# A change to a kernel

A Trainium2 kernel in raw Bass. Each change is traced through the code before it is run; then its result is given, and at the end why.

## The inputs

From the reference program:

~~~python
D_MODEL = 1024
BATCH = 1
SEQ = 512
DEPTH = 1
ROPE_THETA = 500000.0
NORM_EPS = 1e-6
BLOCK_Q = 128
MLA_HEADS = 8
MLA_NOPE_DIM = 64
MLA_ROPE_DIM = 32
MLA_QK_DIM = MLA_NOPE_DIM + MLA_ROPE_DIM
MLA_V_DIM = 64
MLA_Q_RANK = 384
MLA_KV_RANK = 256
MLA_WIDTH = MLA_HEADS * MLA_V_DIM
DIFF_HEADS = 4
DIFF_HEAD_DIM = 64
DIFF_V_DIM = 2 * DIFF_HEAD_DIM
DIFF_ROT_DIM = DIFF_HEAD_DIM // 4
DIFF_QK_WIDTH = DIFF_HEADS * 2 * DIFF_HEAD_DIM
DIFF_WIDTH = DIFF_HEADS * DIFF_V_DIM
N_BRANCHES = 2
IN_SIZES = (MLA_Q_RANK, MLA_KV_RANK, MLA_ROPE_DIM, DIFF_QK_WIDTH, DIFF_QK_WIDTH, DIFF_WIDTH, N_BRANCHES * D_MODEL)
IN_WIDTH = MLA_Q_RANK + MLA_KV_RANK + MLA_ROPE_DIM + 2 * DIFF_QK_WIDTH + DIFF_WIDTH + N_BRANCHES * D_MODEL
FFN_HIDDEN = ((-(-8 * D_MODEL // 3) + 255) // 256) * 256
CHUNK = 64
EPS = 1e-6
ATT_HEADS = 16
ATT_KV_HEADS = 2
HEAD_DIM = 64
ATT_GROUP = ATT_HEADS // ATT_KV_HEADS
ATT_WIDTH = ATT_HEADS * HEAD_DIM
KV_WIDTH = ATT_KV_HEADS * HEAD_DIM
def setup_inputs(seed=0):
    out = dict(first_inputs(seed))
    for name, value in second_inputs(seed + 1).items():
        if name != "x":
            out[name + "_2"] = value
    return out
def setup_inputs(seed=0):
    import zlib
    import numpy as np
    out = dict(_drawn_inputs(seed))
    spreads = {}
    factors = {'norm_mix_g': 3.063,
     'b_gate': 3.195,
     'mla_q_norm_g': 8.0,
     'mla_kv_norm_g': 8.0,
     'diff_lambda_k1': 8.0,
     'diff_lambda_q2': 8.0,
     'diff_subln_g': 6.647,
     'norm_ffn_g': 3.972,
     'norm_final_g': 2.842,
     'norm_g_2': 3.021,
     'b_merge_2': 24.562,
     'att_sinks_2': 64.0,
     'sg_b_2': 2.905,
     'sg_ln_g_2': 8.0,
     'sg_ln_b_2': 29.666}
    for name, (base, spread) in spreads.items():
        noise = np.random.default_rng([zlib.crc32(name.encode()), seed]).standard_normal(out[name].shape)
        drawn = base * np.exp(spread * noise) if base else spread * noise
        out[name] = __import__('jax').numpy.asarray(drawn.astype(out[name].dtype))
    for name, factor in factors.items():
        out[name] = (out[name] * factor).astype(out[name].dtype)
    return out
~~~

## The kernel

This version passes the check below. Parts that the changes do not touch are left out, as marked.

~~~python
import math
from contextlib import ExitStack
import concourse.bass as bass
from concourse import mybir
ALU = mybir.AluOpType
ACT = mybir.ActivationFunctionType
AX = mybir.AxisListType
F32 = mybir.dt.float32
F32R = mybir.dt.float32r
I32 = mybir.dt.int32
P = 128
S = 512
# ... lines 13 to 17 left out
NEG = -1e30
MH, MN, MR, MV = 8, 64, 32, 64
# ... lines 20 to 22 left out
DH, DD, DV = 4, 64, 128
# ... lines 24 to 26 left out
AH, AG, AD = 16, 2, 64
CHUNK = 64
# ... lines 29 to 69 left out
LAG = 3
# ... lines 71 to 91 left out
MLA_STEPS = 4 * MH + LAG
MLA_STREAM = Stream(U0["dk"], [48] * 4, [0, 0, 2] + [(5, 4, 2, 4)[p % 4] for p in range(3, 4 * MH)] + [5] * LAG)
SPLIT_AT = {14: 0, 20: 1, 27: 2, MLA_STEPS: 3}
DIFF_STEPS = 4 * DH + LAG + 4
DIFF_STREAM = Stream(U0["gate_m"] + 1, [24, 48, 24, 48, 24, 48, 24, 48],
                     [2] * 4 * DH + [4] * LAG + [5, 5, 5, 0])
WIN_PIECES = 32
WIN_STEPS = WIN_PIECES + LAG + 2
# ... lines 100 to 111 left out
def build(nc, A):
    with ExitStack() as ctx:
        def sem(name):
            return ctx.enter_context(nc.semaphore(name))
        def sems(names):
            return [sem(n) for n in names.split()]
        def keep(name, shape, dt=F32):
            return ctx.enter_context(nc.sbuf_tensor(name, shape, dt))
        def overlay(*tensors):
            with ExitStack() as sub:
                return [sub.enter_context(nc.sbuf_tensor(n, s, d)) for n, s, d in tensors]
# ... lines 123 to 128 left out
        ident_r = keep("ident_r", [P, P], F32R)
        causal_r = keep("causal_r", [P, P], F32R)
        window_r = keep("window_r", [P, 2, 2 * P], F32R)
        col, hcol = keep("col", [P, 64]), keep("hcol", [P, 64])
        assert NCOLS <= 64
        small = keep("small", [P, 384])
# ... lines 135 to 159 left out
        with ExitStack() as b2:
            def b2keep(name, shape, dt=F32):
                return b2.enter_context(nc.sbuf_tensor(name, shape, dt))
            def b2share(*tensors):
                with ExitStack() as sub:
                    return [sub.enter_context(nc.sbuf_tensor(n, s, d)) for n, s, d in tensors]
# ... lines 166 to 168 left out
            q_split, k_hi, k_lo, v2, prob2, pt2, a_tok = b2share(
                ("q_split", [P, AH, S], F32R), ("k_hi", [P, AG, S], F32R), ("k_lo", [P, AG, S], F32R),
                ("v2", [P, TT, P], F32), ("prob2", [P, 4, S], F32), ("pt2", [P, 2, S], F32), ("a_tok", [P, 2, S], F32))
# ... lines 172 to 180 left out
        ps_s = ctx.enter_context(nc.psum_tensor("ps_s", [P, 2, S], F32))
        ps_t = ctx.enter_context(nc.psum_tensor("ps_t", [P, S], F32))
        ps_o = ctx.enter_context(nc.psum_tensor("ps_o", [P, S], F32))
        def gain(row, k):
            return gain2[:, k:k + 1] if row == "norm_g_2" else col[:, ROW0[row] + k:ROW0[row] + k + 1]
        def side_bank(k):
            return (ps_s[:, 0, :], ps_s[:, 1, :], ps_t[:, :], ps_o[:, :])[k % 4]
# ... lines 188 to 197 left out
        dsink, esink, den2, rden2 = cut(8), cut(8), cut(8), cut(8)
# ... lines 199 to 217 left out
        dve_chain, act_chain, pool_chain = sems("dve_chain act_chain pool_chain")
# ... lines 219 to 240 left out
        (win_s_full, win_max_made, win_exp_made, win_t_full, win_pt_made, win_pv_done, z_tanh, sink_diff,
         sink_exp, a_kept, a_turned, a_gated, at_hi_made, at_lo_made) = sems(
            "win_s_full win_max_made win_exp_made win_t_full win_pt_made win_pv_done z_tanh sink_diff sink_exp "
            "a_kept a_turned a_gated at_hi_made at_lo_made")
# ... lines 245 to 310 left out
        def _(sp):
# ... lines 312 to 335 left out
            sp.dma_start(pos_i[:, :], A["positions"].broadcast_to([P, S])).then_inc(pos_landed, 16)
            straight(1)
            for i, name in enumerate(("diff_lambda_q1", "diff_lambda_k1", "diff_lambda_q2", "diff_lambda_k2")):
                sp.dma_start(lamv[:, i, :], A[name].broadcast_to([P, DD])).then_inc(lam_landed, 16)
            sp.dma_start(sinkb, A["att_sinks_2"].broadcast_to([P, AH])).then_inc(sink_landed, 16)
# ... lines 341 to 368 left out
            sp.dma_start(gf_b[:, :], A["norm_final_g"].rearrange("(a d) -> a d", a=1).broadcast_to([P, D])
# ... lines 370 to 372 left out
            for u in range(U0["q2"], NU):
                if u == U0["za"] + 1:
                    sp.dma_start(wg_in[:, :, :], A["sg_w_2"].rearrange("a g i j -> i (a g) j")).then_inc(wg_landed, 16)
                if u == U0["u2"] + 2:
                    sp.wait_ge(win_pv_done, WIN_PIECES)
                    sp.wait_ge(a_turned, 8)
                    sp.dma_start(sgb_b[:, :, :].rearrange("p g i -> p (g i)"),
                                 A["sg_b_2"].rearrange("a g i -> a (g i)").broadcast_to([P, D])
                                 ).then_inc(sgb_landed, 16)
                    sp.dma_start(lng_b[:, :], A["sg_ln_g_2"].broadcast_to([P, D])).then_inc(ln_landed, 16)
                    sp.dma_start(lnb_b[:, :], A["sg_ln_b_2"].broadcast_to([P, D])).then_inc(ln_landed, 16)
                if u == U0["wo"]:
                    sp.wait_ge(vs_normed, TT)
                    sp.dma_start(lng_b[:, :], A["final_g_2"].rearrange("(a d) -> a d", a=1).broadcast_to([P, D])
# ... lines 387 to 399 left out
        def _(pool):
# ... lines 401 to 408 left out
            pool.affine_select(out=tmp[:, 0, 0:P], in_=tmp[:, 0, 0:P], compare_op=ALU.is_ge, fill=NEG, base=0,
                               pattern=[[-1, P]], channel_multiplier=1).then_inc(consts_made, 1)
            wv = tmp[:, 1, :].rearrange("p (e n) -> p e n", e=2)
            for e in range(2):
                pool.wait_ge(consts_made, 2 * e + 1)
                pool.memset(wv[CHUNK:P, e, 0:CHUNK], NEG).then_inc(consts_made, 1)
                pool.wait_ge(consts_made, 2 * e + 2)
                pool.memset(wv[0:CHUNK, e, 2 * P - CHUNK:2 * P], NEG).then_inc(consts_made, 1)
# ... lines 417 to 453 left out
        def _(act):
# ... lines 455 to 506 left out
            def diff_q_hi(hd):
                act.wait_ge(d_roped, DH + hd + 1)
                for e in range(2):
                    rr = slice(e * DD, e * DD + DD)
# ... lines 511 to 537 left out
            for k in range(1, 4):
                cc = slice(512 * k, 512 * k + 512)
# ... lines 540 to 600 left out
            NP = 4 * MH
            for p in range(MLA_STEPS + 3):
                if p > LAG and (p - LAG - 1) % 4 == 3 and p - LAG - 1 < NP:
                    h = (p - LAG - 1) // 4
                    rr = slice((h % 2) * MV, (h % 2) * MV + MV)
                    act.wait_ge(pv_done, p - LAG)
                    nc.scalar.activation(om_hi[rr, h // 2, :], ps_o[rr, :], ACT.Copy).then_inc(o_hi_made, 1)
                if LAG <= p < NP + LAG:
                    q = p - LAG
# ... lines 610 to 614 left out
                if p < NP:
# ... lines 616 to 619 left out
                    nc.scalar.activation(prob[:, p % 4, 0:n], ps_s[:, p % 2, 0:n], ACT.Exp,
# ... lines 621 to 638 left out
            NP = 4 * DH
            for p in range(DIFF_STEPS + 1):
                hd, r = (p - LAG - 4) // 4, (p - LAG - 4) % 4
                if 0 <= hd < DH and r == 0:
# ... lines 643 to 646 left out
                    for t in range(TT):
                        c = 4 * (hd % 2) + t
                        nc.scalar.activation(o_sb[:, t * P:(t + 1) * P], ps_o[:, t * P:(t + 1) * P], ACT.Copy,
# ... lines 650 to 655 left out
                if LAG <= p < NP + LAG:
                    q = p - LAG
# ... lines 658 to 662 left out
                if p < NP:
                    n = P * (p % 4 + 1)
                    for e, out in enumerate((prob[:, p % 4, 0:n], p2[:, p % 2, 0:n])):
# ... lines 666 to 672 left out
                        nc.scalar.activation(out, ps_s[:, e, 0:n], ACT.Exp, bias=nmax[:, b:b + 1],
# ... lines 674 to 769 left out
            for i in range(4):
                if i:
                    hi(uq2 + i + 2)
                for m in range(2):
                    n = 2 * i + m
                    act.wait_ge(q2_roped, n + 1)
                    for e in range(2):
                        rr = slice(e * AD, e * AD + AD)
# ... lines 778 to 787 left out
            for g in range(AG):
                for e in range(2):
                    nc.scalar.activation(k_hi[e * AD:e * AD + AD, g, :], kv[g * AD:g * AD + AD, 1, :], ACT.Copy
# ... lines 791 to 797 left out
            NP = WIN_PIECES
            for p in range(WIN_STEPS + 1):
                if LAG <= p < NP + LAG:
                    q = p - LAG
                    act.wait_ge(win_t_full, q + 1)
                    if q >= 2:
                        act.wait_ge(win_pv_done, q - 1)
# ... lines 805 to 810 left out
                if p < NP:
                    b = p // 8
                    act.wait_ge(win_max_made, p + 1)
                    if p >= 4:
                        act.wait_ge(win_t_full, p - 3)
                    for e in range(2):
                        j0 = 0 if b else P
                        j = 16 * (b % 2) + window_head(p % 8, e)
                        nc.scalar.activation(prob2[:, p % 4, e * 256 + j0:e * 256 + 256],
                                             ps_s[:, p % 2, e * 256 + j0:e * 256 + 256], ACT.Exp,
                                             bias=nm2[:, j:j + 1], accum_out=rs2[:, j:j + 1]
                                             ).then_inc(win_exp_made, 1)
                if p >= 1 and (p - 1) % 4 == 3 and p - 1 < NP:
# ... lines 824 to 891 left out
        def _(dve):
            V = nc.vector
            chain = [0]
            def link(ins):
                chain[0] += 1
                ins.then_inc(dve_chain, 1)
                return chain[0]
            def after(n):
                dve.wait_ge(dve_chain, n)
# ... lines 901 to 964 left out
            link(V.tensor_copy(ident_r[:, :], ident[:, :]))
            dve.wait_ge(consts_made, 5)
            link(V.tensor_copy(causal_r[:, :], tmp[:, 0, 0:P]))
            after(link(V.tensor_copy(window_r[:, :, :], tmp[:, 1, :].rearrange("p (e n) -> p e n", e=2))))
# ... lines 969 to 974 left out
            for t in range(TT):
# ... lines 976 to 981 left out
                tb = slice(t * P, (t + 1) * P)
# ... lines 983 to 985 left out
            for k in range(1, 4):
                dve.wait_ge(norm_hi, k + 1)
                cc = slice(512 * k, 512 * k + 512)
# ... lines 989 to 1033 left out
            V.tensor_copy(xr_b[:, :], ps_o[:, :]).then_inc(xr_spread, 1)
            after(link(V.tensor_copy(col[:, 8:NCOLS], ps_s[:, 0, 8:NCOLS])))
            link(V.tensor_tensor(gain2, col[:, ROW0["norm_g_2"]:ROW0["norm_g_2"] + KD], ps_s[:, 0, NCOLS:NROWS], ALU.mult))
# ... lines 1037 to 1063 left out
            rr = slice(MN, MQ)
# ... lines 1065 to 1117 left out
            def diff_q_lo(hd):
                for e in range(2):
                    rr, other = slice(e * DD, e * DD + DD), slice((1 - e) * DD, (1 - e) * DD + DD)
# ... lines 1121 to 1127 left out
            NP = 4 * MH
            for p in range(MLA_STEPS + 3):
                if p < NP:
# ... lines 1131 to 1135 left out
                    V.tensor_reduce(nmax[:, b:b + 1], ps_s[:, p % 2, 0:n], AX.X, ALU.max, negate=True
                                    ).then_inc(max_made, 1)
                if p > LAG and (p - LAG - 1) % 4 == 3 and p - LAG - 1 < NP:
                    h = (p - LAG - 1) // 4
                    rr = slice((h % 2) * MV, (h % 2) * MV + MV)
                    dve.wait_ge(o_hi_made, h + 1)
                    V.tensor_tensor(om_lo[rr, h // 2, :], ps_o[rr, :], om_hi[rr, h // 2, :].bitcast(F32), ALU.subtract
                                    ).then_inc(o_free, 1)
                if 1 <= p <= NP:
# ... lines 1145 to 1183 left out
            NP = 4 * DH
            for p in range(DIFF_STEPS + 1):
                hd, r = (p - LAG - 4) // 4, (p - LAG - 4) % 4
# ... lines 1187 to 1192 left out
                if p < NP:
                    n = P * (p % 4 + 1)
                    for e in range(2):
# ... lines 1196 to 1199 left out
                        V.tensor_reduce(nmax[:, b:b + 1], ps_s[:, e, 0:n], AX.X, ALU.max, negate=True
                                        ).then_inc(diff_max_made, 1)
                if 1 <= p <= NP:
# ... lines 1203 to 1285 left out
            after(link(V.tensor_copy(xr_b[:, :], ps_o[:, :])))
# ... lines 1287 to 1316 left out
            def down_rows(n):
                for t in range(TT):
                    u, cc = ud + 6 * n + 5, slice(512 * n, 512 * n + 512)
# ... lines 1320 to 1334 left out
                        norm_lo_chunk("norm_g_2", 2 * KD, k)
            for k in range(4, KD):
                norm_lo_chunk("norm_g_2", 2 * KD, k)
            lo(U0["q2"] + 1)
            dve.wait_ge(down_squared, 16)
            add_parts(2)
            after(link(V.tensor_scalar(var[:, 0:4], ssq[:, 0:4], 1.0 / D, EPS, ALU.mult, ALU.add)))
            after(link(V.tensor_scalar(var[:, 4:8], var[:, 0:4], EPS, None, ALU.mult)))
            after(link(V.scalar_tensor_tensor(out=var[:, 4:8], in0=ssq[:, 4:8], scalar=1.0 / D, in1=var[:, 4:8],
                                              op0=ALU.mult, op1=ALU.add)))
            rsqrt_of(8, made=3)
            lo(U0["q2"] + 2)
            dve.wait_ge(xr_turned, 3)
            after(link(V.tensor_copy(xr_b[:, :], ps_o[:, :])))
            dve.wait_ge(sincos_made, 3)
            for i in range(2):
                link(V.tensor_tensor(rope2[:, i, :], rope2[:, i, :], xr_b[:, :], ALU.mult))
            after(chain[0])
            def q_rests(n):
                for e in range(2):
                    rr, other = slice(e * AD, e * AD + AD), slice((1 - e) * AD, (1 - e) * AD + AD)
                    dve.wait_ge(q2_hi_made, 2 * n + e + 1)
                    V.tensor_tensor(q_split[other, 2 * n + e, :], prob2[rr, n % 2, :],
                                    q_split[rr, 2 * n + e, :].bitcast(F32), ALU.subtract).then_inc(q2_lo_made, 1)
            dve.wait_ge(norm_turned, 3 * KD)
            for i in range(4):
                u = U0["q2"] + i
                if i:
                    lo(u + 2)
                for m in range(2):
                    n = 2 * i + m
                    if n >= 2:
                        dve.wait_ge(q2_lo_made, 2 * (n - 1))
                    rope_bank(u, m, prob2[:, m, :], rope2, swap8, AD ** -0.5, q2_roped, n + 1)
                    if n:
                        q_rests(n - 1)
            u = U0["kv2"]
            rope_bank(u, 0, kv[:, 1, :], rope2, swap8, 1.0, k_roped, 1)
            q_rests(7)
            def normed(dst, u, m):
                V.tensor_tensor(dst, bank(u, m), xr_b[:, :], ALU.mult).then_inc(bank_free, 1)
            normed(kv[:, 0, :], u, 1)
            def z_bank(m, n):
                dve.wait_ge(z_tanh, n + 1)
                V.scalar_tensor_tensor(out=gu[:, n, :], in0=tmp[:, m, :], scalar=1.0, in1=gu[:, n, :], op0=ALU.add,
                                       op1=ALU.mult).then_inc(z_gated, 1)
            for i in range(4):
                u = U0["za"] + i
                lo(u + 1)
                if i == 0:
                    dve.wait_ge(v_turned, 1)
                    V.tensor_copy(v2[:, :, :], ps_t[:, :].rearrange("p (t n) -> p t n", t=TT)).then_inc(v2_made, 1)
                    for g in range(AG):
                        dve.wait_ge(k_hi_made, 2 * g + 2)
                        for e in range(2):
                            V.tensor_tensor(k_lo[e * AD:e * AD + AD, g, :], kv[g * AD:g * AD + AD, 1, :],
                                            k_hi[g * AD:g * AD + AD, g, :].bitcast(F32), ALU.subtract
                                            ).then_inc(k_lo_made, 1)
                V.scalar_tensor_tensor(out=res[:, i, :], in0=res[:, i, :], scalar=rstd[:, i:i + 1], in1=gf_b[:, :],
                                       op0=ALU.mult, op1=ALU.mult).then_inc(x3_made, 1)
                for m in range(2):
                    normed(gz[:, 2 * i + m, :], u, m)
                if i == 3:
                    dve.wait_ge(x3_made, TT)
                    for hb in range(2):
                        dve.wait_ge(wg_turned, hb + 1)
                        link(V.tensor_copy(wg_t[:, 4 * hb:4 * hb + 4, :],
                                           (ps_t, ps_o)[hb][:, :].rearrange("p (g n) -> p g n", g=4)))
                    after(chain[0])
                    V.memset(wg_t[CHUNK:P, :, 0:CHUNK], 0.0).then_inc(wg_made, 1)
            NP = WIN_PIECES
            dve.wait_ge(sink_landed, 16)
            after(link(V.tensor_scalar(nsinkb, sinkb, -1.0, None, ALU.mult)))
            for p in range(WIN_STEPS + 2):
                if p >= LAG + 2 and (p - LAG - 2) % 4 == 3 and p - LAG - 2 < NP:
                    g8 = (p - LAG - 2) // 4
                    b, c0 = g8 // 2, 4 * (g8 % 2)
                    dve.wait_ge(a_turned, g8 + 1)
                    if g8 == 0:
                        dve.wait_ge(za_made, KD)
# ... lines 1415 to 1420 stand in the diff
                    j = 16 * (b % 2) + h
# ... lines 1422 to 1427 stand in the diff
                if p >= 1 and (p - 1) % 4 == 3 and p - 1 < NP:
                    g8 = (p - 1) // 4
# ... lines 1430 to 1435 stand in the diff
                    g8 = (p - LAG) // 4
                    jj = 16 * (g8 // 2 % 2) + 8 * (g8 % 2)
# ... lines 1438 to 1449 stand in the diff
                    normed(gu[:, 2 * (u - U0["zs"]) + m, :], u, m)
                for h in range(2):
                    for u in WIN_STREAM.started(p - 3 - h):
                        lo_half(u + 1, h)
            for i in range(4):
                u = U0["u2"] + i
                lo(u + 1)
                for m in range(2):
                    dve.wait_ge(z_gated, KD) if i == 0 else dve.wait_ge(u_gated, 2 * i + m - 1)
                    normed(tmp[:, m, :], u, m)
                for m in range(2):
                    c = 2 * i + m
                    dve.wait_ge(gelu_made, c + 1)
                    V.scalar_tensor_tensor(out=gu[:, c, :], in0=tmp[:, m, :], scalar=0.5, in1=gu[:, c, :],
                                           op0=ALU.mult, op1=ALU.mult).then_inc(u_gated, 1)
                for c in (2 * i, 2 * i + 1):
                    dve.wait_ge(at_hi_made, c + 1)
                    V.tensor_tensor(at_lo[:, c, :], gz[:, c, :], at_hi[:, c, :].bitcast(F32), ALU.subtract
                                    ).then_inc(at_lo_made, 1)
            for i in range(4):
                u = U0["vs"] + i
                lo(u + 1)
                for t in range(TT if i % 2 else 0):
                    n = 4 * (i // 2) + t
                    dve.wait_ge(gelu_made, 8 + n + 1)
                    V.tensor_reduce(vsum[:, n:n + 1], vs[:, t, 512 * (i // 2):512 * (i // 2) + 512], AX.X, ALU.add
                                    ).then_inc(bank_free, 1)
            dve.wait_ge(bank_free, freed(U0["ga"] - 1, 3))
            after(link(V.tensor_reduce(mean, vsum[:, 0:8].rearrange("p (i t) -> p t i", i=2), AX.X, ALU.add)))
            after(link(V.tensor_scalar(mean, mean, 1.0 / D, None, ALU.mult)))
            V.tensor_scalar(nmean, mean, -1.0, None, ALU.mult).then_inc(vs_summed, 1)
            lo(U0["ga"] + 1)
            def layer_norm(t):
                c0 = link(V.tensor_scalar(vs[:, t, :], vs[:, t, :], mean[:, t:t + 1], rstd[:, t:t + 1], ALU.subtract,
                                          ALU.mult))
                after(c0)
                after(link(V.tensor_tensor(vs[:, t, :], vs[:, t, :], lng_b[:, :], ALU.mult)))
                V.tensor_tensor(vs[:, t, :], vs[:, t, :], lnb_b[:, :], ALU.add).then_inc(vs_normed, 1)
            dve.wait_ge(vs_squared, TT)
            rsqrt(TT, 1.0 / D)
            dve.wait_ge(ln_landed, 32)
            for i in range(4):
                u = U0["ga"] + i
                if i:
                    lo(u + 1)
                layer_norm(i)
                dve.wait_ge(at_lo_made, KD)
                for m in range(2):
                    normed(gz[:, 2 * i + m, :], u, m)
            for i in range(4):
                u = U0["att"] + i
                lo(u + 1)
                for m in range(2):
                    c = 2 * i + m
                    dve.wait_ge(sig_made, c + 1)
                    V.tensor_tensor(gz[:, c, :], bank(u, m), gz[:, c, :], ALU.mult).then_inc(bank_free, 1)
            dve.wait_ge(sgb_landed, 16)
            for g in range(8):
                if g % 2 == 0:
                    lo(U0["gs"] + g // 2 + 1)
                dve.wait_ge(mix_full, g + 1)
                tb = tmp[:, g % 2, :]
                if g >= 2:
                    dve.wait_ge(sg_lo_made, g - 1)
                after(link(V.tensor_tensor(tb.rearrange("p (b n) -> p b n", b=TT),
                                           side_bank(g).rearrange("p (b n) -> p b n", b=TT),
                                           sgb_b[:, g:g + 1, :].broadcast_to([P, TT, P]), ALU.add)))
                V.tensor_tensor(tb, tb, gu[:, g, :], ALU.mult).then_inc(mix_gated, 1)
                dve.wait_ge(sg_hi_made, g + 1)
                V.tensor_tensor(at_lo[:, g, :], tb, at_hi[:, g, :].bitcast(F32), ALU.subtract).then_inc(sg_lo_made, 1)
                normed(gu[:, g, :], U0["gs"] + g // 2, g % 2)
            for i in range(4):
                u = U0["sgo"] + i
                lo(u + 1)
                for m in range(2):
                    c = 2 * i + m
                    dve.wait_ge(sig_made, KD + c + 1)
                    V.tensor_tensor(gu[:, c, :], bank(u, m), gu[:, c, :], ALU.mult).then_inc(bank_free, 1)
                    dve.wait_ge(bank_free, freed(u, m))
                    V.tensor_tensor(gu[:, c, :], gu[:, c, :], gz[:, c, :], ALU.add).then_inc(y_sum, 1)
# ... lines 1530 to 1532 left out
            for i in range(4):
# ... lines 1534 to 1538 left out
                for t in range(TT if i % 2 else 0):
                    cc = slice(512 * (i // 2), 512 * (i // 2) + 512)
# ... lines 1541 to 1547 left out
        def _(pe):
            T = nc.tensor
# ... lines 1550 to 1556 left out
            def unit(u, s, bank_slot, due, kind, k, w, acts, a=0, b=None, chunk_waits=None, w_by_chunk=False,
# ... lines 1558 to 1570 left out
                for i, n in enumerate(order):
# ... lines 1572 to 1582 left out
                    if kind == "F":
                        ins = T.matmul(ps_mm[:, 2 * bank_slot + m, :], wt[:, kk, m * P:(m + 1) * P],
                                       acts[ap][:, kk, :], start=(r == 0), stop=(r == per - 1),
                                       skip_group_check=chunk_waits is not None)
                    else:
                        tt, r2 = r // (3 * k), r % (3 * k)
                        t = 2 * m + tt
                        ins = T.matmul(ps_mm[:, 2 * bank_slot + m, tt * w:(tt + 1) * w],
# ... lines 1591 to 1596 left out
            def wide_unit(u, acts, chunk_waits=None, w_by_chunk=False, token_done=None):
# ... lines 1598 to 1609 left out
                for t, kk in order:
# ... lines 1611 to 1615 left out
                    for n, (wp, ap) in enumerate(PASSES):
                        ins = T.matmul(ps_mm[:, (2 * (g % 2) + t) % 4, :], acts[ap][:, k0 + kk, t * P:(t + 1) * P],
# ... lines 1618 to 1634 left out
            def keep_warm(n):
                for _ in range(n):
                    T.matmul(ps_o[:, :], ident_r[:, :], window_r[:, :, :].rearrange("p e n -> p (e n)"),
                             start=True, stop=True)
            def turn_chunks(src, n, base):
                for t in range(TT):
                    for done, count in scaled_when(t, n, norm_scaled, norm_scaled_act):
                        pe.wait_ge(done, count)
                    for k in range(4):
                        ins = T.transpose(side_bank(k)[:, t * P:(t + 1) * P], src[:, t, k * P:(k + 1) * P],
# ... lines 1645 to 1647 left out
                for k in range(4, KD):
                    pe.wait_ge(norm_lo, base + k - 3)
                    for t in range(TT):
                        ins = T.transpose(side_bank(k)[:, t * P:(t + 1) * P], src[:, t, k * P:(k + 1) * P], ident[:, :])
# ... lines 1652 to 1655 left out
            T.transpose(ps_mm[:, 3, 0:8], rows[0:8, :], ident[0:8, 0:8]).then_inc(cols_turned, 1)
            def turn_x(t, k):
                out = side_bank(k)[:, t * P:(t + 1) * P] if k else ps_mm[:, t, 0:P]
                return T.transpose(out, x_in[:, t, k * P:(k + 1) * P], ident[:, :])
            def first_products(t, kk):
                for n, (wp, ap) in enumerate(PASSES):
                    ins = T.matmul(ps_mm[:, t, :], acts_x[ap][:, kk, t * P:(t + 1) * P],
# ... lines 1663 to 1688 left out
            T.transpose(ps_s[:, 0, 0:NROWS], rows[0:NROWS, :], ident[0:NROWS, 0:NROWS])
            pe.wait_ge(rstd_made, 1)
            for t in range(TT):
                ins = T.transpose(ps_o[:, t * P:(t + 1) * P], rstd[:, 12 + t:13 + t].broadcast_to([P, P]), ident[:, :])
            ins.then_inc(xr_turned, 1)
            straight(2, "T", acts_x)
            wide_unit(U0["dv"], acts_x)
            pe.wait_ge(lat_scaled, 2 * TT)
            for i in range(6):
                if i >= 4:
                    pe.wait_ge(lat_lo, i - 3)
                for t in range(TT):
                    if i < 5:
                        ins = T.transpose(side_bank(i)[:, t * P:(t + 1) * P], lat[:, t, i * P:(i + 1) * P], ident[:, :])
                    else:
                        ins = T.transpose(side_bank(i)[0:MQ, t * P:(t + 1) * P], lat[:, t, LAT - MQ:LAT], ident[:, :])
# ... lines 1705 to 1716 left out
            NP = 4 * MH
            for p in range(MLA_STEPS):
                if p < NP:
# ... lines 1720 to 1725 left out
                    sb_ = ps_s[:, p % 2, :]
                    T.matmul(sb_[:, 0:n], qm[0:MQ, h, t * P:(t + 1) * P], km[0:MQ, h, 0:n], start=True, stop=False)
                    T.matmul(sb_[:, n - P:n], ident_r[:, :], causal_r[:, :], start=False, stop=True
                             ).then_inc(s_full, 1)
                q = p - LAG
                if q >= 0:
# ... lines 1732 to 1735 left out
                    for j in range(t + 1):
                        ins = T.transpose(ps_t[:, j * P:(j + 1) * P], prob[:, q % 4, j * P:(j + 1) * P], ident[:, :])
                    ins.then_inc(t_full, 1)
                stream(MLA_STREAM, p, lambda u: acts_x)
                if q >= 0:
# ... lines 1741 to 1746 left out
                    hh = slice((h // 2) * 2 * MV, (h // 2 + 1) * 2 * MV)
                    for j in range(t + 1):
                        ins = T.matmul(ps_o[:, t * P:(t + 1) * P], vm[:, j, hh],
# ... lines 1750 to 1755 left out
            NP = 4 * DH
            for p in range(DIFF_STEPS):
                if p < NP:
                    h, t = p // 4, p % 4
                    n = P * (t + 1)
                    for e in range(2):
# ... lines 1762 to 1766 left out
                        for k in (kd_hi, kd_lo):
                            T.matmul(ps_s[:, e, 0:n], qd[:, 2 * h + e, t * P:(t + 1) * P], k[:, 2 * h + e, 0:n],
                                     start=(k is kd_hi), stop=False)
                        T.matmul(ps_s[:, e, n - P:n], ident_r[:, :], causal_r[:, :], start=False, stop=True
                                 ).then_inc(diff_s_full, 1)
                q = p - LAG
                turned = 7 <= q < NP and (q - 7) % 4 == 0
# ... lines 1774 to 1776 left out
                if 0 <= q < NP:
# ... lines 1778 to 1783 left out
                    for j in range(t + 1):
                        ins = T.transpose(ps_t[:, j * P:(j + 1) * P], prob[:, q % 4, j * P:(j + 1) * P], ident[:, :])
                    ins.then_inc(diff_t_full, 1)
                stream(DIFF_STREAM, p, streamed, (0.5, 1) if turned else (0, 1))
                if 0 <= q < NP:
# ... lines 1789 to 1792 left out
                    for j in range(t + 1):
                        ins = T.matmul(ps_o[:, t * P:(t + 1) * P], pt[:, q % 2, j * P:(j + 1) * P],
                                       dv[:, j, h * DV:(h + 1) * DV], start=(j == 0), stop=(j == t))
                    ins.then_inc(diff_pv_done, 1)
                if q >= 6 and (q - 6) % 4 == 0:
                    hd = (q - 6) // 4
                    pe.wait_ge(o_scaled, 4 * hd + 4)
                    pe.wait_ge(diff_pt_made, min(q + 1, NP))
                    for t in range(TT):
                        ins = T.transpose(ps_t[:, t * P:(t + 1) * P], o_sb[:, t * P:(t + 1) * P], ident[:, :])
# ... lines 1803 to 1809 left out
            def turn_token(u, t, ks):
                pe.wait_ge(bank_free, freed(u, t))
                for k in ks:
                    if t == 0 and k >= 4:
                        pe.wait_ge(norm_lo, KD + k - 3)
                    ins = T.transpose(side_bank(k)[:, t * P:(t + 1) * P], res[:, t, k * P:(k + 1) * P], ident[:, :])
# ... lines 1816 to 1821 left out
            def turn_last(t):
                if t:
                    turn_token(U0["out"] + 3, t - 1, range(4, KD))
            for i in range(4):
                if i < 2:
                    pe.wait_ge(merged_lo, 4 * (i + 1))
                wide_unit(U0["out"] + i, (mg_hi, mg_lo), token_done=(None, None, turn_first, turn_last)[i])
            uf = U0["ffn"]
            gf = group_of(uf)
            def turn_rest(kk):
                if kk == 2:
                    turn_token(U0["out"] + 3, 3, range(4, KD))
            unit(uf, uf % 2, gf % 2, lambda m: bank_due(gf, m), "F", 8, 256, acts_x, chunk_waits=(norm_lo, KD),
                 begin_chunk=turn_rest)
            pe.wait_ge(rstd_made, 2)
            for t in range(TT):
                ins = T.transpose(ps_o[:, t * P:(t + 1) * P], rstd[:, t:t + 1].broadcast_to([P, P]), ident[:, :])
            ins.then_inc(xr_turned, 1)
            unit(uf + 1, (uf + 1) % 2, (gf + 1) % 2, lambda m: bank_due(gf + 1, m), "F", 8, 256, acts_x)
            with pe.Fori(1, KF // 2) as j:
                for h in range(2):
                    def due(m):
                        pe.wait_ge(bank_free, j * 4 + (freed(uf + h, m) - 4))
                    unit(j * 2 + (uf + h), (uf + h) % 2, (gf + h) % 2, due, "F", 8, 256, acts_x)
            def turn_y(n, t, ks):
                pe.wait_ge(bank_free, freed(U0["down"] + 6 * n + 5, t))
                for k in ks:
                    if t == 0 and k >= 4:
                        pe.wait_ge(norm_lo, 2 * KD + k - 3)
                    ins = T.transpose(side_bank(k)[:, t * P:(t + 1) * P], res[:, t, k * P:(k + 1) * P], ident[:, :])
                    if t == TT - 1:
                        ins.then_inc(norm_turned, 1)
            def turn_y_first(t):
                if t == 1:
                    for tt in range(TT):
                        turn_y(0, tt, range(4))
            def turn_y_last(t):
                if t:
                    turn_y(1, t - 1, range(4, KD))
            for i in range(12):
                if i < 6:
                    pe.wait_ge(h_lo_made, sum(DOWN_K[0][:i + 1]))
                wide_unit(U0["down"] + i, (h_hi, h_lo), token_done={8: turn_y_first, 11: turn_y_last}.get(i))
            def turn_y_rest(kk):
                if kk == 2:
                    turn_y(1, 3, range(4, KD))
            uq2 = U0["q2"]
            unit(uq2, uq2 % 2, group_of(uq2) % 2, lambda m: bank_due(group_of(uq2), m), "F", 8, 256, acts_x,
                 chunk_waits=(norm_lo, 2 * KD), begin_chunk=turn_y_rest)
            straight(uq2 + 1, "F", acts_x, 0, 12)
            pe.wait_ge(rstd_made, 3)
            for t in range(TT):
                ins = T.transpose(ps_o[:, t * P:(t + 1) * P], rstd[:, 4 + t:5 + t].broadcast_to([P, P]), ident[:, :])
            ins.then_inc(xr_turned, 1)
            straight(uq2 + 1, "F", acts_x, 12, 48)
            for i in (2, 3):
                straight(uq2 + i, "F", acts_x)
            straight(U0["kv2"], "F", acts_x)
            straight(U0["za"], "F", acts_x)
            pe.wait_ge(bank_free, freed(U0["kv2"], 1))
            for t in range(TT):
                ins = T.transpose(ps_t[:, t * P:(t + 1) * P], kv[:, 0, t * P:(t + 1) * P], ident[:, :])
            ins.then_inc(v_turned, 1)
            for i in range(1, 4):
                straight(U0["za"] + i, "F", acts_x)
                if i == 3:
                    pe.wait_ge(wg_landed, 16)
                    pe.wait_ge(v2_made, 1)
                    for hb in range(2):
                        for g in range(4):
                            ins = T.transpose((ps_t, ps_o)[hb][:, g * P:(g + 1) * P], wg_in[:, 4 * hb + g, :],
                                              ident[:, :])
                        ins.then_inc(wg_turned, 1)
            pe.wait_ge(k_lo_made, 4)
            pe.wait_ge(q2_lo_made, AH)
            NP = WIN_PIECES
            for p in range(WIN_STEPS):
                if p < NP:
                    b, i = p // 8, p % 8
                    if p >= 2:
# ... lines 1902 to 1918 stand in the diff
                    if q == 0:
                        pe.wait_ge(wg_made, 1)
                    pe.wait_ge(win_exp_made, 2 * (q + 1))
                    if q >= 1:
                        pe.wait_ge(win_pt_made, q)
                    if q >= 5 and (q - 5) % 4 == 0:
                        pe.wait_ge(a_gated, (q - 5) // 4 + 1)
                    for e in range(2):
                        for kb in range(0 if q // 8 else 1, 2):
                            c = (2 * e + kb) * P
                            ins = T.transpose(ps_t[:, c:c + P], prob2[:, q % 4, c:c + P], ident[:, :])
                    ins.then_inc(win_t_full, 1)
                stream(WIN_STREAM, p, lambda u: acts_x)
                if q >= 4 and q % 4 == 0:
                    g8 = (q - 4) // 4
                    pe.wait_ge(a_kept, g8 + 1)
                    pe.wait_ge(win_pt_made, min(q + 1, NP))
                    for c in range(4):
                        ins = T.transpose(ps_t[:, c * P:(c + 1) * P], a_tok[:, g8 % 2, c * P:(c + 1) * P], ident[:, :])
                    ins.then_inc(a_turned, 1)
                if 0 <= q < NP:
                    b, i = q // 8, q % 8
                    pe.wait_ge(win_pt_made, q + 1)
                    if q % 4 == 0 and q:
                        pe.wait_ge(a_kept, q // 4)
                    for e in range(2):
                        o = window_head(i % 4, e) * AD
                        for kb in range(0 if b else 1, 2):
                            c = (2 * e + kb) * P
                            ins = T.matmul(ps_o[:, o:o + AD], pt2[:, q % 2, c:c + P],
                                           v2[:, b - 1 + kb, (i // 4) * AD:(i // 4 + 1) * AD],
                                           start=(kb == (0 if b else 1)), stop=(kb == 1))
                    ins.then_inc(win_pv_done, 1)
            for i in range(4):
                straight(U0["u2"] + i, "F", acts_x)
            for i in range(4):
                wide_unit(U0["vs"] + i, acts_x)
            for i in range(4):
                straight(U0["ga"] + i, "F", acts_x)
            pe.wait_ge(at_lo_made, KD)
            for i in range(4):
                straight(U0["att"] + i, "F", (at_hi, at_lo))
            pe.wait_ge(vs_normed, TT)
            for g in range(8):
                if g >= 4:
                    pe.wait_ge(sg_lo_made, g - 3)
                for b in range(TT):
                    ins = T.matmul(side_bank(g)[:, b * P:(b + 1) * P], vs[:, b, g * P:(g + 1) * P], wg_t[:, g, :],
                                   start=True, stop=True)
                ins.then_inc(mix_full, 1)
                straight(U0["gs"] + g // 2, "F", acts_x, 24 * (g % 2), 24 * (g % 2) + 24)
            pe.wait_ge(sg_lo_made, 8)
            for i in range(4):
                straight(U0["sgo"] + i, "F", (at_hi, at_lo))
            for i in range(4):
                if i < 2:
                    pe.wait_ge(y_lo_made, 4 * (i + 1))
                wide_unit(U0["wo"] + i, acts_x)
_INS = ["x", "positions", "norm_mix_g", "w_in", "b_gate", "mla_q_norm_g", "mla_w_uq", "mla_kv_norm_g", "mla_w_ukv",
        "diff_lambda_q1", "diff_lambda_k1", "diff_lambda_q2", "diff_lambda_k2", "diff_subln_g", "w_branch_mla",
        "w_branch_diff", "w_out", "norm_ffn_g", "w_ffn_gate", "w_ffn_up", "w_ffn_down", "norm_final_g", "norm_g_2",
        "w_in_2", "b_merge_2", "att_sinks_2", "sg_w_2", "sg_b_2", "sg_ln_g_2", "sg_ln_b_2", "w_att_out_2",
        "w_sg_out_2", "w_o_2", "final_g_2"]
def rope_frequencies():
    import numpy as np
    f = np.zeros((P, 2), np.float32)
    theta = np.float64(500000.0)
    for i in range(MR // 2):
        w = np.float32(theta ** (-2.0 * i / MR))
        for r in range(0, P, MR):
            f[r + i, 0], f[r + MR // 2 + i, 0] = -w, w
    rot = DD // 4
    for i in range(rot // 2):
        w = np.float32(theta ** (-2.0 * i / rot))
        for r in (0, DD):
            f[r + i, 1], f[r + rot // 2 + i, 1] = -w, w
    return f
def kernel(**inputs):
    import numpy as np
    import concourse.bacc as bacc
# ... lines 1999 to 2011 left out
~~~

## The check

Each version is built for the chip and then run in the instruction-level simulator with its race detector on. The run must end, and the outputs must be finite and agree with the reference within bounds. A version can fail by a data race, a semaphore race, a deadlock, NaN or inf, wrong values, a read of memory that it has not written, or a refusal by the build. The simulator fills memory that was never written with NaN and refuses most reads of bytes that still belong to an earlier tile.

## Change 1, to the kernel above

~~~diff
--- before.py
+++ after.py
@@ -1415,6 +1415,12 @@
                     g = gz[:, c0:c0 + 4, b * P:b * P + P]
                     V.tensor_tensor(g, ps_t[:, :].rearrange("p (c n) -> p c n", c=4), g, ALU.mult
                                     ).then_inc(a_gated, 1)
+                if p >= LAG + 1 and (p - LAG - 1) % 4 == 3 and p - LAG - 1 < NP:
+                    g8 = (p - LAG - 1) // 4
+                    dve.wait_ge(win_pv_done, 4 * g8 + 4)
+                    V.tensor_tensor(a_tok[:, g8 % 2, :].rearrange("p (h n) -> p h n", h=8),
+                                    ps_o[:, :].rearrange("p (h n) -> p h n", h=8),
+                                    rden2.unsqueeze(2).broadcast_to([P, 8, AD]), ALU.mult).then_inc(a_kept, 1)
                 if p < NP:
                     b, i = p // 8, p % 8
                     h = window_head(i, 0)
@@ -1422,6 +1428,11 @@
                     j0 = 0 if b else P
                     dve.wait_ge(win_s_full, p + 1)
                     mx = nmax[:, 2 * (p % 4):2 * (p % 4) + 2]
+                    sc = ps_s[:, p % 2, :].rearrange("p (e n) -> p e n", e=2)
+                    outside = link(V.memset(sc[0:CHUNK, :, 2 * P - CHUNK:2 * P], NEG))
+                    if b:
+                        outside = link(V.memset(sc[CHUNK:P, :, 0:CHUNK], NEG))
+                    after(outside)
                     after(link(V.tensor_reduce(mx, ps_s[:, p % 2, :].rearrange("p (e n) -> p e n", e=2)[:, :, j0:256],
                                                AX.X, ALU.max, negate=True)))
                     V.tensor_tensor(nm2[:, j:j + 3:2], mx, nsinkb[:, h:h + 3:2], ALU.min).then_inc(win_max_made, 1)
@@ -1430,6 +1441,7 @@
                     jj = 16 * (g8 // 2 % 2) + 8 * (g8 % 2)
                     if g8:
                         dve.wait_ge(sink_exp, g8)
+                    dve.wait_ge(win_max_made, p)
                     V.tensor_tensor(dsink, sinkb[:, 8 * (g8 % 2):8 * (g8 % 2) + 8], nm2[:, jj:jj + 8], ALU.add
                                     ).then_inc(sink_diff, 1)
                 if p >= LAG and (p - LAG) % 4 == 3 and p - LAG < NP:
@@ -1438,12 +1450,6 @@
                     dve.wait_ge(sink_exp, g8 + 1)
                     after(link(V.tensor_tensor(den2, rs2[:, jj:jj + 8], esink, ALU.add)))
                     after(link(V.reciprocal(rden2, den2)))
-                if p >= LAG + 1 and (p - LAG - 1) % 4 == 3 and p - LAG - 1 < NP:
-                    g8 = (p - LAG - 1) // 4
-                    dve.wait_ge(win_pv_done, 4 * g8 + 4)
-                    V.tensor_tensor(a_tok[:, g8 % 2, :].rearrange("p (h n) -> p h n", h=8),
-                                    ps_o[:, :].rearrange("p (h n) -> p h n", h=8),
-                                    rden2.unsqueeze(2).broadcast_to([P, 8, AD]), ALU.mult).then_inc(a_kept, 1)
                 for u, m in WIN_STREAM.banks.get(p - 1, ()):
                     z_bank(m, 2 * (u - U0["zs"]) + m)
                 for u, m in WIN_STREAM.banks.get(p, ()):
@@ -1902,17 +1908,13 @@
                         pe.wait_ge(win_exp_made, 2 * (p - 1))
                     j0 = 0 if b else P
                     k0 = (b - 1) * P if b else 0
-                    ends = slice(0, 4, 3) if b else slice(3, 4)
-                    T.matmul(ps_s[:, p % 2, :].rearrange("p (e c n) -> p e c n", e=2, c=4)[:, :, ends, :],
-                             ident_r[:, :], window_r[:, :, :].rearrange("p e (c n) -> p e c n", c=4)[:, :, ends, :],
-                             start=True, stop=False, skip_group_check=True)
                     for e in range(2):
                         h = window_head(i, e)
                         out = ps_s[:, p % 2, e * 256 + j0:e * 256 + 256]
                         T.matmul(out, q_split[:, h, b * P:(b + 1) * P], k_hi[:, i // 4, k0:(b + 1) * P],
-                                 start=False, stop=False, skip_group_check=True)
+                                 start=True, stop=False)
                         ins = T.matmul(out, q_split[:, h, b * P:(b + 1) * P], k_lo[:, i // 4, k0:(b + 1) * P],
-                                       start=False, stop=(e == 1), skip_group_check=True)
+                                       start=False, stop=True)
                     ins.then_inc(win_s_full, 1)
                 q = p - LAG
                 if 0 <= q < NP:
~~~

### Trace

1. The hunks, in order.
 - DVE: the `a_tok` block (reads `ps_o` and `rden2`, writes `a_tok[:, g8 % 2]`, increments `a_kept`) is placed ahead of the `if p < NP` block.
 - DVE: one or two `V.memset(..., NEG)` on `ps_s[:, p % 2]`, linked to `dve_chain`, before the max reduction.
 - DVE: `dve.wait_ge(win_max_made, p)` before `dsink`.
 - DVE: the old place of the `a_tok` block is emptied.
 - PE: the window matmul into `ps_s[:, p % 2]` is removed; the score matmuls now use `start=True` on each `e`'s first, `stop=True` on each `e`'s second, and no longer skip the group check.

2. The moved `a_tok` block: can its earlier wait close a cycle? It runs at p = 4·g8+7 and waits for `win_pv_done` ≥ 4·g8+4. PE issues that PV at its step p = q+3 = 4·g8+6. The only work that now falls behind the wait is the mask, reduction and `win_max_made` of piece 4·g8+7.
 - g8 = 0: DVE stands at p=7 waiting for PV of q=3. PE step 6 issues scores 6 (needs `win_exp_made` ≥ 10, pieces 0 to 4), transposes q=3 (needs 8, pieces 0 to 3), then PV, which needs `win_pt_made` ≥ 4. ACT gives pt of q=3 in its step 6, before `exp` 6, so it needs at most maxima through piece 5. DVE has done 0 to 6. No need for max 7.
 - g8 = 3: DVE at p=19 waits for 16; PE step 18 needs exps through piece 16. DVE has done 18.
 - g8 = 7: DVE at p=35, where `p < NP` is false; the order within the iteration is unchanged in effect.
 The streamed banks (`normed`, `z_bank`, `lo_half`) stood behind the `a_tok` block before as well, so no new edge arises for them. The printed ACT lines show the pt branch first and the exp branch after it; lines 805 to 810 between them are left out, but an ACT action at step 4·g8+6 that waited for max 4·g8+7 would need scores that DVE has not yet been allowed to reduce; no printed line points that way.

3. The other side of `a_kept`. PE waits at q = 4·g8+4 (p = 4·g8+7) with `pe.wait_ge(a_kept, g8 + 1)`, and before PV of the same q. DVE supplies it in iteration 4·g8+7 after a wait on PE step 4·g8+6 only. That closes. PE cannot overwrite `ps_o` during the read, since the next PV waits for `a_kept` at `q // 4`; nor does PE share the bank then, as the awaited PV increment sits on the last matmul of q = 4·g8+3.

4. Data of the moved block. Is `rden2` complete? `after(link(V.reciprocal(rden2, den2)))` runs at p = 4·g8+6, one iteration earlier, and is waited on. The next reciprocal is at 4·g8+10, with linked waits of iterations 4·g8+8 and 4·g8+9 behind the read (for the last groups the `a_kept` consumers, through `a_turned` at 4·g8+8, do it). Slot `a_tok[g8 % 2]` was last read by the transposes of group g8−2, and `dve.wait_ge(a_turned, g8 - 1)` ran at p = 4(g8−2)+8 = 4·g8. Closed.

5. Mask geometry. The setup writes NEG in `wv[CHUNK:P, e, 0:CHUNK]` and `wv[0:CHUNK, e, 2 * P - CHUNK:2 * P]`, for both e. The identity matmul put row r of that onto score partition r. The new memsets write partitions 0–63, columns 192–255 of each 256-column half, always, and partitions 64–127, columns 0–63 only for b ≥ 1. The old `ends` was block 3 alone for b=0 and blocks 0 and 3 otherwise: the same cells. The unmasked cells of those blocks had 0 added.
 Values: formerly score + about −1e30 (`window_r` is F32R), in which ordinary scores are lost to fp32 rounding; now −1e30 in fp32. After max and exp both give 0. Each row still keeps unmasked keys: at b=0 row 0 has columns 128–191. No row is wholly NEG.

6. Legality of the memset. `ps_s` is F32, so each element is a full 4-byte word, which the Trainium skill's PSUM page allows VectorE to write. Shape [64, 2, 64], partition starts 0 and 64, one bank (2 × 256 × 4 = 2048 bytes). The dims after the first are element steps within the partition.

7. Is the memset ordered against PE's writes and ACT's reads? `dve.wait_ge(win_s_full, p + 1)` precedes it; the increment sits on the last matmul of e=1, and the TensorE page states that matmuls complete in program order, so both halves have landed. `after(outside)` takes the last linked value: at b=0 one increment, at b ≥ 1 two, and reaching the second count requires both, as each instruction adds one. Then the reduction reads. The same-engine read-after-write is thus covered by a semaphore, which the VectorE page says is needed.
 ACT reads only after `win_max_made` ≥ p+1, incremented by the `nm2` operation, which follows the waited reduction.
 PE rewrites bank p%2 at step p+2, after `win_exp_made` ≥ 2·(p+1): both exps of pieces 0 to p. Meanwhile PE step p+1 writes the other slot, a different bank. At p=0 and 1 DVE waits for PE's own writes first. At p=31, slot 1, the same order holds. No collision.

8. Accumulation bits. Does `start=True` for e=1 damage e=0? PE order per piece: e=0 k_hi (start), e=0 k_lo (add, stop), e=1 k_hi (start), e=1 k_lo (add, stop). The PSUM page says the start clears bits over the bank and not data. e=0 is complete by then, so its sums stay; e=1's k_lo adds only to columns that e=1 k_hi has just set. The groups are never open together, so the group check has nothing to object to. Outputs: columns 128–255 and 384–511 for b=0, 0–255 and 256–511 otherwise.
 Unwritten columns at b=0 (0–127, 256–383): the reduction starts at `j0`=128, the exps too, the memset lies at 192–255 of each half, and the transposes start at kb=1. No unwritten cell is read.

9. `dve.wait_ge(win_max_made, p)` before `dsink`: fires at p = 4, 8, …, 32. By then DVE has issued p+1 increments (32 in all at p=32), none of which follows this wait. At p=32 it orders the `nm2` write of piece 31 before the read, which is needed there since no reduction intervenes. At p=4 the `nm2` write of piece 4 may still be in flight; the read covers cells `jj` to `jj+7` of pieces 0 to 3, and `nsinkb[:, h:h + 3:2]` with `nm2[:, j:j + 3:2]` keeps each group of four pieces in its eight cells only as `window_head` gives it; its lines are left out and unchanged. Only DVE increments the semaphore, in order.

10. Removed matmul: did something else lean on it? `window_r` is still built and used by `keep_warm`. No increment or wait was on the removed instruction; the wait on `win_exp_made` in front of it now guards the first score matmul.

11. Weighing. The riskiest new access is the DVE memset into a PSUM bank that PE fills and ACT drains; `dve.wait_ge(win_s_full, p + 1)`, `after(outside)` and PE's `win_exp_made` wait close it on three sides. The moved wait leaves enough lead, one piece more than PE requires. The mask cells match exactly. No fault found; the version is expected to pass.

Verdict before the run: it passes the check (chance of passing: 93 in 100).

### Result

The version passed the check. It also gave the right result on a Trainium2 chip.

## Why change 1 passed

A near version failed with a data race:

~~~text
RaceCondition: Single-core race (core 0)
READ(small) without proper synchronization with prior op WRITE(small) which is DVE instruction #898, but this READ is only synchronized with DVE instructions through #897.
Prior Instruction I-3773 : DVE TensorTensor wait:S[dve_chain]>=277 out=[dt.float32@small_set+186:[[384, 128], [2, 2]]] in=[dt.float32@small_set+102:[[384, 128], [1, 2]], dt.float32@small_set+154:[[384, 128], [2, 2]]] op=AluOpType.min  update:S[win_max_made]++1
[cut]
~~~

From that version to this one:

~~~diff
--- before.py
+++ after.py
@@ -1442,4 +1442,5 @@
                     if g8:
                         dve.wait_ge(sink_exp, g8)
+                    dve.wait_ge(win_max_made, p)
                     V.tensor_tensor(dsink, sinkb[:, 8 * (g8 % 2):8 * (g8 % 2) + 8], nm2[:, jj:jj + 8], ALU.add
                                     ).then_inc(sink_diff, 1)
~~~

The easiest break is the read of `nm2` by the `dsink` instruction. At p = 32 the `if p < NP` block no longer runs, so no `after(link(V.tensor_reduce(...)))` stands between piece 31's `nm2` write and that read. The added `dve.wait_ge(win_max_made, p)` then asks for 32, which is exactly piece 31's increment.

The near version lacks only that line. Its message names the writer: a TensorTensor `min` into `small` that updates `win_max_made`, DVE #898, with the reader synchronized only through #897. The reader is likely `V.tensor_tensor(dsink, ...)`, and the trip likely p = 32, since for p = 4 to 28 the same iteration's waited reduction follows the write it must see.

The starting kernel had no such wait. There the `a_tok` multiply of p = 31 (g8 = 6) stood after the `nm2` write, and this change moves it ahead. That it was the protection is likely, inferred from "through #897"; the streamed work in between is partly left out. The VectorE skill page says a same-engine read-after-write needs a semaphore or one intervening DVE instruction; it measured a per-partition scalar and a tile's tail, not this form.

The PSUM mask is held by `win_s_full`, `after(outside)` and PE's `win_exp_made` wait.

The trace in hindsight. The forecast was right. Step 9 decided it: it placed the need for the new wait at p = 32, "since no reduction intervenes", which fits the near version's message. It did not connect this with the moved `a_tok` block, which had stood between write and read at p = 31, and step 11 ranked the PSUM memset as riskier. Step 9's cell grouping rested on `window_head`, step 5's "0 added" on the left-out fill of `tmp`, and step 2's deadlock check on left-out ACT lines; the simulator pass settles these for the simulated run, and the correct chip result for that run on the chip.

To carry over. When an instruction is moved out from between a VectorE write and a later VectorE read of the same bytes, check each trip, above all the first one past the guarded block, for a semaphore wait that covers the write.
